# Final RMS norm of the second trunk: scheduling of the sum-of-squares passes around the last down-projection product

A Trainium2 kernel in Tile, reviewed for correctness before it was run.

## The reference

~~~python
import jax, jax.numpy as jnp
from jax import lax
import numpy as np
D_MODEL = 1024
BATCH = 1
SEQ = 1024
DEPTH = 1
DEC_BATCH = 1
DEC_SEQ = 1024
PAST_LEN = 128
N_META = 16
GRID_W = 64
HEAD_DIM = 64
N_Q_HEADS = 8
N_KV_HEADS = 2
ATTN_WIDTH = N_Q_HEADS * HEAD_DIM
KV_WIDTH = N_KV_HEADS * HEAD_DIM
LRU_WIDTH = D_MODEL - ATTN_WIDTH
LRU_BLOCKS = 8
LRU_BLOCK_W = LRU_WIDTH // LRU_BLOCKS
IN_WIDTH = ATTN_WIDTH + 2 * KV_WIDTH + 2 * LRU_WIDTH
CONV_W = 4
CONV_LEFT = 2
LRU_C = 8.0
ROPE_AXIS_DIM = HEAD_DIM // 2
ROPE_THETA = 10000.0
Q_BLOCK = 128
FFN_HIDDEN = -(-8 * D_MODEL // (3 * 256)) * 256
EPS = 1e-6
kernel_name = "hymba_griffin_axial_gqa_encoder"
def rms_norm(x, g):
    xf = x.astype(jnp.float32)
    y = xf * lax.rsqrt(jnp.mean(xf * xf, axis=-1, keepdims=True) + EPS)
    return (y * g.astype(jnp.float32)).astype(x.dtype)
def axial_rope_tables(n_tokens):
    n_rows = n_tokens // GRID_W
    row = jnp.repeat(jnp.arange(n_rows), GRID_W).astype(jnp.float32)
    col = jnp.tile(jnp.arange(GRID_W), n_rows).astype(jnp.float32)
    freqs = ROPE_THETA ** (-jnp.arange(0, ROPE_AXIS_DIM, 2, dtype=jnp.float32) / ROPE_AXIS_DIM)
    ang = jnp.concatenate([row[:, None] * freqs, col[:, None] * freqs], axis=-1)
    ang = jnp.concatenate([jnp.zeros((N_META, ang.shape[1]), jnp.float32), ang], axis=0)
    return jnp.cos(ang), jnp.sin(ang)
def rotate_half_split(xp, c, s):
    h = xp.shape[-1] // 2
    x1, x2 = xp[..., :h], xp[..., h:]
    c = c[None, :, None, :]
    s = s[None, :, None, :]
    return jnp.concatenate([x1 * c - x2 * s, x2 * c + x1 * s], axis=-1)
def apply_axial_rope(x, cos, sin):
    xf = x.astype(jnp.float32)
    hf = ROPE_AXIS_DIM // 2
    xr = rotate_half_split(xf[..., :ROPE_AXIS_DIM], cos[:, :hf], sin[:, :hf])
    xc = rotate_half_split(xf[..., ROPE_AXIS_DIM:], cos[:, hf:], sin[:, hf:])
    return jnp.concatenate([xr, xc], axis=-1).astype(x.dtype)
def gqa_attention(q, k, v):
    B, L = q.shape[0], q.shape[1]
    G = N_Q_HEADS // N_KV_HEADS
    q = (q * (HEAD_DIM ** -0.5)).reshape(B, L, N_KV_HEADS, G, HEAD_DIM)
    def block(qb):
        s = jnp.einsum('bqkgd,bskd->bkgqs', qb, k).astype(jnp.float32)
        p = jax.nn.softmax(s, axis=-1).astype(v.dtype)
        return jnp.einsum('bkgqs,bskd->bqkgd', p, v)
    o_meta = block(q[:, :N_META]).reshape(B, N_META, ATTN_WIDTH)
    n_real = L - N_META
    nb = n_real // Q_BLOCK
    q_real = jnp.moveaxis(q[:, N_META:].reshape(B, nb, Q_BLOCK, N_KV_HEADS, G, HEAD_DIM), 1, 0)
    o_real = lax.map(block, q_real)
    o_real = jnp.moveaxis(o_real, 0, 1).reshape(B, n_real, ATTN_WIDTH)
    return jnp.concatenate([o_meta, o_real], axis=1)
def centred_depthwise_conv(x, w, b):
    L = x.shape[1]
    xp = jnp.pad(x, ((0, 0), (CONV_LEFT, CONV_W - 1 - CONV_LEFT), (0, 0)))
    out = b
    for j in range(CONV_W):
        out = out + xp[:, j:j + L] * w[j]
    return out
def _lin_combine(e1, e2):
    a1, b1 = e1
    a2, b2 = e2
    return a1 * a2, a2 * b1 + b2
def rg_lru_bidirectional(x, w_a, b_a, w_x, b_x, lam):
    B, L, W = x.shape
    xf = x.astype(jnp.float32)
    xb = xf.reshape(B, L, LRU_BLOCKS, LRU_BLOCK_W)
    ga = jnp.einsum('blhi,dhij->dblhj', xb, w_a.astype(jnp.float32)).reshape(2, B, L, W)
    gx = jnp.einsum('blhi,dhij->dblhj', xb, w_x.astype(jnp.float32)).reshape(2, B, L, W)
    r = jax.nn.sigmoid(ga + b_a.astype(jnp.float32)[:, None, None, :])
    i = jax.nn.sigmoid(gx + b_x.astype(jnp.float32)[:, None, None, :])
    log_a = -LRU_C * jax.nn.softplus(-lam.astype(jnp.float32))[:, None, None, :] * r
    a = jnp.exp(log_a)
    u = jnp.sqrt(-jnp.expm1(2.0 * log_a)) * (i * xf[None])
    h_f = lax.associative_scan(_lin_combine, (a[0], u[0]), axis=1)[1]
    h_b = lax.associative_scan(_lin_combine, (a[1], u[1]), axis=1, reverse=True)[1]
    return (h_f + h_b).astype(x.dtype)
def trunk(x, meta_tokens, norm_mix_g, w_in, q_norm_g, k_norm_g, conv_w, conv_b,
          lru_w_a, lru_b_a, lru_w_x, lru_b_x, lru_lam, attn_out_g, lru_out_g, w_out,
          norm_ffn_g, w_gate_up, w_down, final_norm_g):
    B, n_tok = x.shape[0], x.shape[1]
    cos, sin = axial_rope_tables(n_tok)
    h = jnp.concatenate([jnp.broadcast_to(meta_tokens.astype(x.dtype)[None], (B, N_META, D_MODEL)), x], axis=1)
    L = h.shape[1]
    splits = np.cumsum([ATTN_WIDTH, KV_WIDTH, KV_WIDTH, LRU_WIDTH]).tolist()
    for l in range(DEPTH):
        xn = rms_norm(h, norm_mix_g[l])
        proj = xn @ w_in[l]
        q, k, v, lru_in, lru_gate = jnp.split(proj, splits, axis=-1)
        q = rms_norm(q.reshape(B, L, N_Q_HEADS, HEAD_DIM), q_norm_g[l])
        k = rms_norm(k.reshape(B, L, N_KV_HEADS, HEAD_DIM), k_norm_g[l])
        v = v.reshape(B, L, N_KV_HEADS, HEAD_DIM)
        q = apply_axial_rope(q, cos, sin)
        k = apply_axial_rope(k, cos, sin)
        attn_o = rms_norm(gqa_attention(q, k, v), attn_out_g[l])
        c = centred_depthwise_conv(lru_in, conv_w[l], conv_b[l])
        rec = rg_lru_bidirectional(c, lru_w_a[l], lru_b_a[l], lru_w_x[l], lru_b_x[l], lru_lam[l])
        lru_o = rms_norm(rec * jax.nn.gelu(lru_gate), lru_out_g[l])
        h = h + jnp.concatenate([attn_o, lru_o], axis=-1) @ w_out[l]
        xn = rms_norm(h, norm_ffn_g[l])
        g, u = jnp.split(xn @ w_gate_up[l], 2, axis=-1)
        h = h + (jax.nn.silu(g) * u) @ w_down[l]
    h = rms_norm(h, final_norm_g)
    return h[:, N_META:]
def setup_inputs(seed: int = 0) -> dict:
    key = jax.random.key(seed)
    ks = jax.random.split(key, 24)
    f32 = jnp.float32
    nrm = lambda k, shape, scale: scale * jax.random.normal(k, shape, f32)
    gain = lambda k, shape: 1.0 + 0.02 * jax.random.normal(k, shape, f32)
    u = jax.random.uniform(ks[14], (DEPTH, 2, LRU_WIDTH), f32, minval=0.9, maxval=0.999)
    s = u ** (1.0 / LRU_C)
    lru_lam = jnp.log(s) - jnp.log1p(-s)
    return {
        "x_prompt": jax.random.normal(ks[0], (BATCH, SEQ, D_MODEL), f32),
        "x_sample": jax.random.normal(ks[1], (DEC_BATCH, DEC_SEQ, D_MODEL), f32),
        "meta_tokens": nrm(ks[2], (N_META, D_MODEL), 1.0),
        "norm_mix_g": gain(ks[3], (DEPTH, D_MODEL)),
        "w_in": nrm(ks[4], (DEPTH, D_MODEL, IN_WIDTH), D_MODEL ** -0.5),
        "q_norm_g": gain(ks[5], (DEPTH, HEAD_DIM)),
        "k_norm_g": gain(ks[6], (DEPTH, HEAD_DIM)),
        "conv_w": nrm(ks[7], (DEPTH, CONV_W, LRU_WIDTH), CONV_W ** -0.5),
        "conv_b": nrm(ks[8], (DEPTH, LRU_WIDTH), 0.01),
        "lru_w_a": nrm(ks[9], (DEPTH, 2, LRU_BLOCKS, LRU_BLOCK_W, LRU_BLOCK_W), LRU_BLOCK_W ** -0.5),
        "lru_b_a": nrm(ks[10], (DEPTH, 2, LRU_WIDTH), 0.01),
        "lru_w_x": nrm(ks[11], (DEPTH, 2, LRU_BLOCKS, LRU_BLOCK_W, LRU_BLOCK_W), LRU_BLOCK_W ** -0.5),
        "lru_b_x": nrm(ks[12], (DEPTH, 2, LRU_WIDTH), 0.01),
        "lru_lam": lru_lam,
        "attn_out_g": gain(ks[15], (DEPTH, ATTN_WIDTH)),
        "lru_out_g": gain(ks[16], (DEPTH, LRU_WIDTH)),
        "w_out": nrm(ks[17], (DEPTH, D_MODEL, D_MODEL), D_MODEL ** -0.5),
        "norm_ffn_g": gain(ks[18], (DEPTH, D_MODEL)),
        "w_gate_up": nrm(ks[19], (DEPTH, D_MODEL, 2 * FFN_HIDDEN), D_MODEL ** -0.5),
        "w_down": nrm(ks[20], (DEPTH, FFN_HIDDEN, D_MODEL), FFN_HIDDEN ** -0.5),
        "final_norm_g": gain(ks[21], (D_MODEL,)),
    }
def reference(x_prompt, x_sample, meta_tokens, norm_mix_g, w_in, q_norm_g, k_norm_g, conv_w, conv_b,
              lru_w_a, lru_b_a, lru_w_x, lru_b_x, lru_lam, attn_out_g, lru_out_g, w_out,
              norm_ffn_g, w_gate_up, w_down, final_norm_g):
    weights = (meta_tokens, norm_mix_g, w_in, q_norm_g, k_norm_g, conv_w, conv_b,
               lru_w_a, lru_b_a, lru_w_x, lru_b_x, lru_lam, attn_out_g, lru_out_g, w_out,
               norm_ffn_g, w_gate_up, w_down, final_norm_g)
    y_prompt = trunk(x_prompt, *weights)
    y_sample = trunk(x_sample, *weights)
    return (y_prompt, y_sample)
_drawn_inputs = setup_inputs
def setup_inputs(seed=0):
    import zlib
    import numpy as np
    out = dict(_drawn_inputs(seed))
    spreads = {}
    factors = {'q_norm_g': 4.66,
     'k_norm_g': 4.675,
     'lru_b_a': 21.95,
     'lru_b_x': 8.0,
     'attn_out_g': 14.993,
     'lru_out_g': 15.025,
     'norm_ffn_g': 5.18,
     'final_norm_g': 7.489}
    for name, (base, spread) in spreads.items():
        noise = np.random.default_rng([zlib.crc32(name.encode()), seed]).standard_normal(out[name].shape)
        drawn = base * np.exp(spread * noise) if base else spread * noise
        out[name] = __import__('jax').numpy.asarray(drawn.astype(out[name].dtype))
    for name, factor in factors.items():
        out[name] = (out[name] * factor).astype(out[name].dtype)
    return out
~~~

## The kernel before

This version passed the check below.

Parts that the change does not touch are left out, as marked.

~~~python
import itertools
from contextlib import ExitStack
import concourse.bass as bass
import concourse.tile as tile
from concourse import mybir
from concourse._compat import with_exitstack
from concourse.masks import make_identity
F32 = mybir.dt.float32
F32R = mybir.dt.float32r
AF = mybir.ActivationFunctionType
ALU = mybir.AluOpType
AX = mybir.AxisListType
PSUM = bass.MemoryType.PSUM
P = 128
D = 1024
KD = D // P
NT = 1024
TT = NT // P
NM = 16
L = NT + NM
HD = 64
NH = 8
NKV = 2
LW = 512
CT = LW // P
HID = 2816
NHT = HID // P
EPS = 1e-6
LRU_C = 8.0
GU = (("P1", "B11"), ("P6", "T2"), ("P2", "B21"), ("P7", "T3"), ("P5", "T1"), ("P4", "T4"), ("P3", "B22"))
FIRST = {"A11": ("B11", "B12"), "A21": ("B11", "B12"), "A12": ("B21", "B22"), "A22": ("B21", "B22")}
DN = ("P1", "P2", "P4", "P5", "P7", "P6", "P3")
NC = NHT // 2
GELU_A = 0.044715
GELU_S = 0.7978845608028654
NEG = -3.0e38
# ... lines 37 to 41 left out
class Engine:
    COST = {
# ... lines 44 to 48 left out
    SYNC = 0.1
    WINDOW = 4096 / 1200.0
# ... lines 51 to 61 left out
    def __getattr__(self, op):
        fn = getattr(self.eng, op)
        def emit(*args, **kw):
# ... lines 65 to 69 left out
            outs = [out] + ([kw["accum_out"]] if "accum_out" in kw else [])
            ins = [a for a in aps if not any(a is o for o in aps[:1])]
            start = plan.ready(ins, outs)
            if op == "dma_start":
# ... lines 74 to 84 left out
            if self.kind == "act":
                cost += 0.05 * hasattr(kw.get("bias"), "ap") + 0.14 * hasattr(kw.get("scale"), "ap")
                sq = AF.Sqrt in args
                if sq != self.sqrt and (sq or op == "activation"):
                    cost += 1.28
                    self.sqrt = sq
# ... lines 91 to 103 left out
class Plan:
    LEAD = 0.3
# ... lines 106 to 130 left out
    def meet(a, b):
        if a[0] >= b[1] or b[0] >= a[1] or a[2] >= b[3] or b[2] >= a[3]:
            return False
        if a[5] == 1 and b[5] == 1:
# ... lines 135 to 141 left out
    def ready(self, ins, outs):
        t = 0.0
        for aps, k in ((ins, 0), (outs, 1)):
            for ap in aps:
# ... lines 146 to 148 left out
                d = self.tiles.get(tile.name)
                if d is None:
                    if k:
                        t = max(t, self.slot_free(tile))
# ... lines 153 to 179 left out
    def tick(self, us=0.0):
        self.now += us
        for e in list(self.tasks):
            if e[0] <= self.now + 1e-6:
                end, self.end = self.end, 0.0
                self.depth += 1
                try:
                    wait = next(e[1])
                    e[0] = max(self.now + 0.05, self.end - self.LEAD) if wait is None else self.now + wait
                except StopIteration:
                    self.tasks.remove(e)
                self.depth -= 1
                self.end = max(self.end, end)
    def live(self, *gs):
        return any(e[1] is g for e in self.tasks for g in gs)
    def idle(self):
        self.now = max(self.now, min(e[0] for e in self.tasks))
# ... lines 197 to 206 left out
def hymba_kernel(ctx, tc, ins, outs, dbg=None):
# ... lines 208 to 214 left out
    sb = ctx.enter_context(tc.tile_pool(name="sb", bufs=1))
    ctx.enter_context(tc.manual_schedule())
    def slot(tag, shape, dt=F32, name=None):
        if tag == "rope":
            return sm.tile(shape, dt, tag=tag, name=name, bufs=1)
        return sb.tile(shape, dt, tag=tag, name=name or tag)
    def fv(ap):
        return ap.bitcast(F32)
    def dump(name, ap):
        if dbg is not None and name in dbg:
            sync.dma_start(out=dbg[name], in_=ap)
    idf = sb.tile([P, P], F32, name="idf")
    make_identity(nc, idf)
    ones2 = sb.tile([P, 2], F32, name="ones2")
    dve.memset(ones2, 1.0)
    negh = sb.tile([P, TT], F32, name="negh")
    dve.memset(negh, -0.5)
    sm = ctx.enter_context(tc.tile_pool(name="sm", bufs=4))
    ps = ctx.enter_context(tc.tile_pool(name="ps", bufs=1, space=PSUM))
    dr = ctx.enter_context(tc.tile_pool(name="dr", bufs=1, space=bass.MemoryType.DRAM))
    ropeC = {n: sb.tile([P, TT, HD], F32, name="ropeC" + n) for n in "qk"}
    ropeS = {n: sb.tile([P, TT, HD], F32, name="ropeS" + n) for n in "qk"}
    gk_b = sb.tile([P, HD], F32, name="gk_b")
    meta_lru = sb.tile([P, CT, NM], F32, name="meta_lru")
    convw = sb.tile([P, CT, 4], F32, name="convw")
    convb = sb.tile([P, CT], F32, name="convb")
    hb_a = sb.tile([P, 2, CT], F32, name="hb_a")
    hb_x = sb.tile([P, 2, CT], F32, name="hb_x")
    c2 = sb.tile([P, 2, CT], F32, name="c2")
    c2n = sb.tile([P, 2, CT], F32, name="c2n")
    c2d = sb.tile([P, 2, CT], F32, name="c2d")
    g_att = sb.tile([P, CT], F32, name="g_att")
    g_lru = sb.tile([P, CT], F32, name="g_lru")
    kmeta = sb.tile([NM, P], F32, name="kmeta")
    vmeta = sb.tile([NM, NKV, P], F32R, name="vmeta")
    pk = sb.tile([P, 2, 2, 4 * NM], F32, name="pk")
# ... lines 251 to 315 left out
    def rstd(src_ss, n, width, cols=1):
        ms = sm.tile([P, cols], F32, tag=f"ms{cols}", name="ms")
        pool.tensor_scalar(ms[:n], src_ss, 1.0 / width, EPS, ALU.mult, ALU.add)
        r = sm.tile([P, cols], F32, tag=f"rs{cols}", name="rs")
        pool.tensor_tensor(r[:n], ms[:n], negh[:n, :cols], ALU.pow)
        return r
    class WStream:
# ... lines 323 to 339 left out
        def split(self, hi=None, lo=None):
# ... lines 341 to 344 left out
            raw = self.raw.pop(i)
            hi = slot(f"wh{(i + self.odd) % 2}", [P, 4, 256], F32R, name="whi") if hi is None else hi
            lo = slot(f"wl{(i + self.odd) % 2}", [P, 4, 256], F32R, name="wlo") if lo is None else lo
            if self.hi_dve and 4 <= i < 10:
                dve.tensor_copy(hi, raw)
# ... lines 350 to 373 left out
    S_Q = [f"s{i}" for i in range(4)]
    S_Z = [f"s{i}" for i in range(4, 8)]
    S_K, S_C, S_CH, S_CL, S_XIN, S_GW, S_GR = (f"s{i}" for i in range(10, 17))
    w_in = ins["w_in"][0]
    w_out = ins["w_out"][0]
    def norm_task(src, dst, g_b, n):
        ss = sm.tile([P, 1], F32, tag="ss", name="ss")
# ... lines 381 to 412 left out
    def p1_begin(T, b):
# ... lines 414 to 423 left out
        for c0 in (0, 256):
            for kh in range(2):
                items.append([(slice(0, 256), wcols(w_in, kh, c0, 256))])
        T.ws = WStream(items, lambda i: pool if b or i > 1 else dve, True, b)
        T.xa, T.xb = (("XH0", "XL0"), ("XH1", "XL1"))[::1 if b == 0 else -1]
        T.xs = [None] * 4
        T.g = sm.tile([P, D], F32, tag="rope", name="gmix", bufs=1)
# ... lines 431 to 435 left out
    XT_TAGS, XN_TAGS = [S_CH, S_CL] + S_Q[0:2], [S_XIN, S_GW] + S_Q[2:4]
# ... lines 437 to 439 left out
    def xnorm(T, t):
        T.xn[t] = slot(XN_TAGS[t % 4], [P, D], name="xn")
        yield from norm_task(T.xt.pop(t), T.xn[t], T.g, P)
        if t + 4 < TT:
            xload(T, t + 4)
    def xload_all(T, ts):
        for t in ts:
            if t in (4, 5):
                if t == 4:
# ... lines 449 to 453 left out
    def xnorm_all(T, ts, mk):
        for t in ts:
            ss = sm.tile([P, 2], F32, tag="ssf", name="ssx")
# ... lines 457 to 465 left out
            T.xdone.add(t)
    def xtrans_all(T, hf, ts, mk, gap):
        for t in ts:
            while t not in T.xdone:
                yield
# ... lines 471 to 474 left out
    def p1(T, b):
        st = ExitStack()
        ps_a = st.enter_context(tc.tile_pool(name="ps_a", bufs=1, space=PSUM))
        T.tset, T.ti = (0, 1, 2), 0
        def bank(tag, shape, name):
            return (ps_a if tag[0] == "a" else ps).tile(shape, F32, tag=tag, name=name)
# ... lines 481 to 486 left out
        def next_t():
            t = last_t.get(T.tset[(T.ti + 1) % len(T.tset)])
            return 0.0 if t is None else plan.last.get(t.name, 0.0) - plan.now
        T.bank, T.bank_t = bank, bank_t
        ws, xs = T.ws, T.xs
# ... lines 492 to 496 left out
        def norm_rope(ps, dst, C, S, nt, H, tmp, done, then=None):
# ... lines 498 to 503 left out
            ss = sm.tile([P, nt * H], F32, tag=f"ssh{nt * H}", name="ssh")
# ... lines 505 to 549 left out
        def q_ropes():
            while (0, 0) not in r_done or b == 0 and live(rp):
                yield
            yield from q_rope(0, 0, rope_tmp(lambda: slot(S_GR, [P, D], name="ropet")))
            while live(*lru_tasks):
                yield
            for qc, t, j in ((1, 0, 0), (0, 2, 6), (1, 2, 13), (0, 4, 20), (1, 4, 27), (0, 6, 35), (1, 6, 43)):
                while (qc, t) not in r_done or T.n_sub < j:
                    yield
                yield from q_rope(qc, t, rope_tmp(lambda: sm.tile([P, D], F32, tag="rope", name="ropet", bufs=1)))
# ... lines 560 to 566 left out
        def kv_meta_post(kp):
# ... lines 568 to 575 left out
            ss = sm.tile([P, NKV], F32, tag="ssh2", name="ssh")
# ... lines 577 to 612 left out
        NB_ = L + NT
        B_ = {}
# ... lines 615 to 679 left out
        def lru_task(ct):
            while b == 0 and live(lr):
                yield
            live_c[ct] = spawn(conv_task(ct))
            while live(live_c[ct]) or T.n_g < ct:
                yield
            if ct == 0:
                while T.n_mm < 1 or b == 1 and live(T.after):
                    yield
                lru_buffers()
# ... lines 690 to 702 left out
            for i, (d, c0, c1) in enumerate([(0, 0, NM), (0, NM, NM + 512), (0, NM + 512, L),
                                             (1, NM + 512, L), (1, NM, NM + 512)]):
                if ct and i == 0:
                    while ct - 1 not in live_f or live(live_f[ct - 1]):
                        yield
                if ct and i == 3:
                    while ct - 1 not in live_r or live(live_r[ct - 1]):
                        yield
                while ct == CT - 1 and i > 3 and live(live_g[ct][i - 3]):
# ... lines 712 to 721 left out
            yield
            while ct == 0 and (T.n_kv == 0 or live(*r0_tasks)):
                yield
            rec = sm.tile([P, NT], F32, tag="rope", name="rec", bufs=1)
# ... lines 726 to 757 left out
        NPIN = len(lin_chunks)
        lru_tasks = []
        T.n_g = T.n_mm = T.n_kv = 0
        class LruMM:
# ... lines 762 to 807 left out
            def rest(self, pins=range(NPIN)):
# ... lines 809 to 811 left out
                for ais in (pins, range(NPIN, NPIN + 2)):
                    for kh in range(2):
                        for ai in ais:
                            self.piece(ai, kh)
                        if kh == 0 and ais is not pins:
                            ws.split()
                            ws.load()
# ... lines 819 to 891 left out
        else:
            second = [tuple(slot(tag, [P, 4, 256], F32R, name="wkv") for tag in tags)
                      for tags in (("s6", "s7"), ("s3", "s5"))]
            early = spawn(split_task(second))
            mm0 = LruMM(0, first)
        mm0.rest(() if b == 0 else range(NPIN))
        if b == 1:
            finish(early)
            ktmp = sm.tile([P, 4, 2, P], F32, tag="rope", name="kropet", bufs=1)
# ... lines 901 to 909 left out
        def z_task():
            while live(T.k_task) or not T.go:
                yield
            zw = T.zw = [slot(t, [P, CT, NT], F32R, name="zw") for t in T.xa]
# ... lines 914 to 983 left out
    def attention(T, b):
# ... lines 985 to 988 left out
        S = s_st.enter_context(tc.tile_pool(name="ps_s", bufs=1, space=PSUM)).tile([P, 3, 512], F32, name="S")
        dve.memset(S[:, 2, 346:348], NEG)
        n_op = [0]
        def out_block(aw, wt, t, c0, n, r):
# ... lines 993 to 995 left out
            for ct in range(CT):
                a_h, a_l = aw(ct)
                w_h, w_l = wt(ct)
                mm3(op, a_h, a_l, w_h, w_l, ct == 0, ct == CT - 1)
                if ct < CT - 1 and (n == 512 or ct == 1):
                    yield
            dve.scalar_tensor_tensor(T.h[:, t, cs_], op, r(), T.h[:, t, cs_], ALU.mult, ALU.add)
# ... lines 1003 to 1016 left out
        def out_l():
# ... lines 1018 to 1026 left out
            spawn(splits((0, 1)))
            while live(T.z_task) or plan.ready([T.zs[:]], []) > plan.now:
                yield
            sp = bank("d1", [P, TT, 2], "sp")
            for t in range(TT):
                pe.matmul(sp[:, t, :], lhsT=T.zs[:, t * P:(t + 1) * P], rhs=ones2, start=True, stop=True)
            ssl = sm.tile([P, TT], F32, tag="ssl", name="ssl")
# ... lines 1034 to 1049 left out
        pt_b = []
        p_tags = [S_GR, "s4", "s5", "s6"]
        mt = slot(S_K, [P, 4, 256], F32R, name="mt")
        vp = mt[:, 0:2].rearrange("p a (b c) -> p a b c", b=2)
# ... lines 1054 to 1083 left out
        NSUB = 4 * NH * 2
# ... lines 1085 to 1095 left out
        KC = [(0, 348), (347, 348), (694, 346)]
# ... lines 1097 to 1107 left out
        def rowmax(j):
            nm_t[j] = sm.tile([P, 1], F32, tag="m3", name="m3")
            dve.tensor_reduce(nm_t[j], S[:, :, :347], AX.XY, ALU.max, negate=True)
        def expo(j):
# ... lines 1112 to 1114 left out
            ssum = sm.tile([P, 1], F32, tag="ssum", name="ssum")
            act.activation(pt.rearrange("p (a b) -> p a b", a=3), S[:, :, :347], AF.Exp, bias=nm, accum_out=ssum)
            p_t[j] = (pt, ssum)
        def normalise(j):
            pt, ssum = p_t[j]
            r = sm.tile([P, 1], F32, tag="rsum", name="rsum")
# ... lines 1121 to 1177 left out
        def a_prep(qb):
            while T.n_l < (3 + qb % 2) * TT or T.a_done < qb - 1 or T.n_at < qb * NH + 4:
                yield
            at = at_t[qb]
# ... lines 1182 to 1202 left out
        def out_a(qb):
            ah, al = a_t[qb]
            rs = []
            def ra(s):
                if not rs:
# ... lines 1208 to 1213 left out
                    ssa = sm.tile([P, 2], F32, tag="ssa", name="ssa")
# ... lines 1215 to 1238 left out
        T.hd = dr.tile([P, TT, D], F32, name=f"hd{b}")
        T.ad = dr.tile([P, 2, 2, NHT // 2, 512], F32, name=f"ad{b}")
        def x2norm(t, g2):
            while T.a_done < X2_OUT[t] or T.n_sub < X2_SUB[t] or not g2 or T.x2_busy or 60 <= T.n_sub and T.n_prep < 4 * CT:
                yield
            T.x2_busy = True
# ... lines 1245 to 1250 left out
        def x2norms():
            g2 = []
            for t in range(TT):
                spawn(x2norm(t, g2))
            while T.a_done < 1 or live(T.ropes):
                yield
            g = sm.tile([P, D], F32, tag="rope", name="gffn", bufs=1)
# ... lines 1258 to 1260 left out
        def ffn_start():
            while T.a_done < 3 or 62 <= T.n_sub and T.n_prep < 4 * CT:
                yield
            T.ffn_begin()
        X = T.X = {}
# ... lines 1266 to 1269 left out
        def x_alloc(n, tags, at=0, both=None):
            tl = both if both is not None else slot(tags[0], [P, 2, 4, 512], F32R, name="x" + n)
            X[n] = (tl[:, 0], [(0, tl[:, 1])])
        def x_trans(n, q, src):
# ... lines 1274 to 1283 left out
        def x_side():
# ... lines 1285 to 1322 left out
            for q in range(4):
                b11, b21, b12, b22 = blocks(q)
                t23 = slot(("s6", "s2")[q % 2], [P, 2, 512], name="t23")
                dve.tensor_tensor(t23[:, 1], b22, b12, ALU.subtract)
                dve.tensor_tensor(t23[:, 0], t23[:, 1], b11, ALU.add)
# ... lines 1328 to 1355 left out
        for j in range(-1, NSUB + 2):
# ... lines 1357 to 1364 left out
            if j == 2:
                assert next(T.q1, None) is None
                pt_b.extend(slot(t, [P, 2, TT, 256], F32R, name="pt") for t in T.xb)
                for part in range(2):
# ... lines 1369 to 1398 left out
        for step in filler:
            tick()
            if next(T.side, False) is False and step is False:
                plan.idle()
        T.out_done = True
        while not T.x_go:
            if next(T.side) is False:
                plan.idle()
            tick()
        finish(ffn_t)
        s_st.close()
    def ffn_stream(T, b):
        wgu, wdn = ins["w_gate_up"][0], ins["w_down"][0]
        ring = (f"wl{1 - b}", "rope", S_CH, S_CL, "s0", "s3", "s1")
        raw_tags = ("wr0", "wr1", f"wh{b}", f"wh{1 - b}")
        trun_tags = ("s4", "s6", S_XIN, S_C, "s2", S_GW)
        T.units = [("gu", p, 0) for p in FIRST] + [("gu", p, t) for t in range(1, NHT) for p, _ in GU] + [("dn", p, c) for p in DN for c in range(NC)]
        cap = len(ring) - 1
# ... lines 1417 to 1423 left out
        A = T.A = {}
# ... lines 1425 to 1471 left out
        def prep_gu(p, t):
# ... lines 1473 to 1482 left out
            src = {"P1": a11, "P2": a12, "P4": a22, "P7": a21, "A11": a11, "A21": a21, "A12": a12, "A22": a22}.get(p)
            if src is None:
                src = sums[t][:, p != "P5"]
            ops[("gu", p, t)] = split(src, pool, 4)
# ... lines 1487 to 1534 left out
        def prep_dn_lo(p, c):
# ... lines 1536 to 1539 left out
            if p in ("P2", "P6", "P3"):
                if c % 2 or c == NC - 1:
                    freed.add((p, c - c % 2))
            elif p in ("P4", "P5"):
                freed.add((p, c))
        n_lo = [0]
        def lows(n):
            while n_lo[0] < min(n, T.n_prep2):
                u = T.units[n_lo[0]]
                if u[0] == "dn":
                    prep_dn_lo(*u[1:])
                n_lo[0] += 1
            load()
        T.n_prep2 = 0
        T.no_rope = False
        def prep(n):
            while T.n_prep2 < len(T.units):
                u = T.units[T.n_prep2]
                need = 1 if u[0] == "gu" else 2
                out = sum(1 if x[0] == "gu" else 2 for x in T.units[n:T.n_prep2])
                if out + need > cap:
                    break
                if T.before_prep(u) is False:
                    break
                (prep_gu if u[0] == "gu" else prep_dn)(*u[1:])
                T.n_prep2 += 1
                load()
            lows(n + 2)
        T.before_prep = lambda u: u[1:] == ("A11", 0)
        load()
        prep(0)
        T.prep_ops = prep
    def ffn(T, b, nxt):
        out = outs[b]
        st = ExitStack()
        ps_d = st.enter_context(tc.tile_pool(name="ps_d", bufs=3, space=PSUM))
        mk_d = Banks(lambda sh, nm: ps_d.tile(sh, F32, tag="d", name=nm), 3)
        units, ops, A = T.units, T.ops, T.A
        T.x_mk = mk_d
        side = T.side
        PB = (("t0", "t1", "t2", "d0"), ("d1", None, None, None))
        def bank(s, i, name):
            tag = PB[s][i]
            return mk_d([P, 512], name) if tag is None else ps.tile([P, 512], F32, tag=tag, name=name)
        st_t = {}
        def gu_post(p, t, bk):
            v = st_t[t]
            if p == "P1":
                act.copy(v.p1, bk)
            elif p == "P6":
                dve.tensor_tensor(v.u2, bk, v.p1, ALU.add)
            elif p == "P2":
                if t == 1:
                    need("T4", 2)
                v.th = slot(S_C, [P, 2, 512], name="th")
                act.activation(v.th[:, 0], bk, AF.Tanh, scale=0.5)
                dve.scalar_tensor_tensor(v.th[:, 0], v.th[:, 0], 1.0, bk, ALU.add, ALU.mult)
            elif p == "P7":
                v.wc = slot("s2", [P, 2, 512], name="wc")
                dve.tensor_tensor(v.wc[:, 0], bk, v.p1, ALU.add)
            elif p == "P5":
                if t == 1:
                    need("T4", 4)
                v.a = slot((S_XIN, S_GW)[t % 2], [P, 2, 512], name="act")
                dve.tensor_tensor(v.a[:, 1], bk, v.wc[:, 0], ALU.add)
            elif p == "P4":
                dve.tensor_tensor(v.a[:, 0], v.wc[:, 0], bk, ALU.subtract)
                dve.scalar_tensor_tensor(v.a[:, 0], v.th[:, 0], 0.5, v.a[:, 0], ALU.mult, ALU.mult)
            else:
                dve.tensor_tensor(v.wc[:, 1], bk, v.u2, ALU.add)
                act.activation(v.th[:, 1], v.wc[:, 1], AF.Tanh, scale=0.5)
                dve.scalar_tensor_tensor(v.th[:, 1], v.th[:, 1], 1.0, v.wc[:, 1], ALU.add, ALU.mult)
                dve.scalar_tensor_tensor(v.a[:, 1], v.th[:, 1], 0.5, v.a[:, 1], ALU.mult, ALU.mult)
                sync.dma_start(out=T.ad[:, :, t % 2, t // 2, :], in_=v.a)
        BANK = {"P1": 0, "P2": 0, "P6": 1, "P7": 1, "P5": 2, "P3": 2, "P4": 3}
        def gu_unit(p, t):
            xn = dict(GU)[p]
            if p == "P1":
                v = st_t[t] = Trunk()
                v.bk = {}
                if t == 1:
                    need("T4", 3)
                pu = slot(("s6", S_GR)[t % 2], [P, 2, 512], name="p1u2")
                v.p1, v.u2 = pu[:, 0], pu[:, 1]
            v = st_t[t]
            i = BANK[p]
            first = i not in v.bk
            if first:
                v.bk[i] = bank(t % 2, i, "gu")
            bk = v.bk[i]
            need(xn, 4)
            wh, wl = ops.pop(("gu", p, t))
            xh, xls = T.X[xn]
            for k in range(4):
                k0, xl = next((k0, x) for k0, x in xls if k0 <= k < k0 + x.shape[1])
                mm3(bk, wh[:, k], wl[:, k], xh[:, k], xl[:, k - k0], first and k == 0, k == 3, not first)
                if t == 1 and k < 3:
                    next(side, None)
            gu_post(p, t, bk)
        def gu_first(p):
            n = tuple(FIRST).index(p)
            if n == 0:
                st_t[0] = Trunk()
                st_t[0].bk = [bank(0, i, "gu") for i in range(4)]
            v = st_t[0]
            wh, wl = ops.pop(("gu", p, 0))
            for half, xn in enumerate(FIRST[p]):
                need(xn, 4)
                xh, xls = T.X[xn]
                bk = v.bk[2 * half + n % 2]
                for k in range(4):
                    k0, xl = next((k0, x) for k0, x in xls if k0 <= k < k0 + x.shape[1])
                    mm3(bk, wh[:, k], wl[:, k], xh[:, k], xl[:, k - k0], n < 2 and k == 0, n >= 2 and k == 3)
                    next(side, None)
                if n == 2 and half == 0:
                    v.a = slot("s5", [P, 2, 512], name="act")
                if n == 2:
                    act.activation(v.a[:, half], bk, AF.Tanh, scale=0.5)
                    dve.scalar_tensor_tensor(v.a[:, half], v.a[:, half], 1.0, bk, ALU.add, ALU.mult)
                elif n == 3:
                    dve.scalar_tensor_tensor(v.a[:, half], v.a[:, half], 0.5, bk, ALU.mult, ALU.mult)
            if n == 1:
                T.b12_free = True
            if n == 3:
                sync.dma_start(out=T.ad[:, :, 0, 0, :], in_=v.a)
        xa, xb = T.xa, T.xb
        def a_load(i, j, c0, tile, at, n):
            sync.dma_start(out=tile[:, at:at + n], in_=T.ad[:, i - 1, j - 1, c0:c0 + n, :])
            for c in range(n):
                A[i, j, c0 + c] = tile[:, at + c]
        last = NHT - 1
        hold = {}
        def gu_hook(p, t):
            if t == last - 1 and p == "P7":
                T.trun_tile(0)
            if t < last:
                return
            if p == "P1":
                a_load(1, 1, 0, slot(xb[0], [P, 8, 512], name="aA"), 0, 8)
                T.trun_tile(2)
            elif p == "P6":
                hold["B"] = slot(xb[1], [P, 8, 512], name="aB")
                a_load(1, 1, 8, hold["B"], 0, 2)
            elif p == "P2":
                hold["C"] = slot(xa[0], [P, 8, 512], name="aC")
                T.trun_tile(4)
            elif p == "P7":
                hold["D"] = slot(xa[1], [P, 8, 512], name="aD")
            elif p == "P5":
                v4 = slot("V", [P, 4, 512], name="aV")
                w, s7 = (slot(x, [P, 2, 512], name="aS") for x in (f"wl{b}", "s7"))
                hold["V"] = v4
                a_load(1, 2, 0, w, 0, 2)
                a_load(1, 2, 2, s7, 0, 2)
            elif p == "P3":
                for c in (6, 8, 10):
                    T.trun_tile(c)
                a_load(1, 1, 10, hold["B"], 2, 1)
                k4, s5 = (slot(x, [P, 2, 512], name="aS") for x in (S_K, "s5"))
                a_load(1, 2, 4, k4, 0, 2)
                a_load(1, 2, 6, s5, 0, 1)
                a_load(1, 2, 7, hold["V"], 0, 4)
                h = T.h = slot("H", [P, TT, D], name="h")
                for t_ in range(TT):
                    sync.dma_start(out=h[:, t_, :], in_=T.hd[:, t_, :])
                a_load(2, 2, 0, hold["C"], 0, 8)
                a_load(2, 2, 8, hold["B"], 3, 3)
                a_load(2, 1, 0, hold["D"], 0, 8)
                a_load(2, 1, 8, hold["B"], 6, 2)
                a_load(2, 1, 10, s5, 1, 1)
        C = {"P1": ((1, 1, 1), (1, 2, 1), (2, 1, 1), (2, 2, 1)), "P2": ((1, 1, 1),), "P3": ((1, 2, 1),),
             "P4": ((2, 1, -1),), "P5": ((1, 2, 1), (2, 2, 1)), "P6": ((1, 2, 1), (2, 1, 1), (2, 2, 1)),
             "P7": ((2, 1, 1), (2, 2, 1))}
        adds = []
        banks = {}
        def add(p, q, i, l, sign, bk):
            hs = T.h[:, 2 * q + i - 1, (l - 1) * 512:l * 512]
            dve.tensor_tensor(hs, hs, bk, ALU.add if sign > 0 else ALU.subtract)
        def dn_unit(p, c):
            n = DN.index(p)
            if c == 0:
                banks[n] = [bank(n % 2, q, "dn") for q in range(4)]
            (sh, sl), (th, tl) = ops.pop(("dn", p, c))
            due = -(-len(adds) // (NC - c)) if p != "P3" else min(2, len(adds))
            for q in range(4):
                mm3(banks[n][q], sh[:, q], sl[:, q], th, tl, c == 0, c == NC - 1)
                if q % 2 and due:
                    due -= 1
                    adds.pop(0)()
            if c == NC - 1:
                assert not adds
                for q in range(4):
                    for i, l, sign in C[p]:
                        adds.append(lambda q=q, i=i, l=l, sign=sign, bk=banks[n][q]: (add(p, q, i, l, sign, bk), T.h_adds.add((p, q, i, l))))
        T.h_adds = set()
        def final_sq(t, hf, junk):
            if hf == 0:
                ssf[t] = sm.tile([P, 2], F32, tag="ssf", name="ssf")
            cs_ = slice(hf * 512, hf * 512 + 512)
            act.activation(junk[:, cs_], T.h[:, t, cs_], AF.Square, accum_out=ssf[t][:, hf:hf + 1])
        def final(t):
            h = T.h
            ss = ssf[t]
            pool.tensor_tensor(ss[:, 0:1], ss[:, 0:1], ss[:, 1:2], ALU.add)
            r = rstd(ss[:, 0:1], P, D)
            yield
            for cs_ in (slice(0, 512), slice(512, D)) if nxt is None and t == TT - 2 else (slice(0, D),):
                dve.scalar_tensor_tensor(h[:, t, cs_], h[:, t, cs_], r, gf_b[:, cs_], ALU.mult, ALU.mult)
                sync.dma_start(out=out[t * P:(t + 1) * P, cs_], in_=h[:, t, cs_])
            yield
        ssf = {}
        XORD, XN_T = (0, 2, 3, 4, 5, 1), ("s4", "s6", S_XIN, S_C, "s2", S_GW)
        def nxt_begin():
            p1_begin(nxt, b + 1)
            junk = slot(S_GR, [P, D], name="junk")
            sync.dma_start(out=nxt.g, in_=bcast_rows(ins["norm_mix_g"][0]))
            for i, t in enumerate(XORD):
                nx_load(t, i)
            xs_alloc(nxt, 0)
            xs_alloc(nxt, 1)
            nxt.xdone = set()
            nxt.nx = [spawn(nx_norm(XORD[i::2], junk), 4.0 + i) for i in range(2)]
            nxt.tr = spawn(nx_trans(junk))
        def nx_load(t, i):
            nxt.xn[t] = slot(XN_T[i], [P, D], name="xn")
            sync.dma_start(out=nxt.xn[t], in_=nxt.x[t * P:(t + 1) * P, :])
        def nx_norm(ts, junk):
            for t in ts:
                ss = sm.tile([P, 1], F32, tag="ss", name="ss")
                act.activation(junk, nxt.xn[t], AF.Square, accum_out=ss)
                yield
                r = rstd(ss, P, D)
                yield
                dve.scalar_tensor_tensor(nxt.xn[t], nxt.xn[t], r, nxt.g, ALU.mult, ALU.mult)
                yield
                nxt.xdone.add(t)
        def nx_trans(junk):
            while not T.d_free:
                yield
            for t in XORD + (6, 7):
                while t not in nxt.xdone:
                    yield
                for hf in range(2):
                    while mk_d.wait() > 0.1:
                        yield mk_d.wait()
                    trans_half(mk_d, nxt.xn[t], nxt.xs, NM + t * P, P, hf)
                    yield 0.6
                if t in (0, 2):
                    nx_load(6 + t // 2, XORD.index(t))
                if t == 2:
                    nxt.nx.append(spawn(nx_norm((6, 7), junk), 3.0))
        T.d_free = False
        cur = [0]
        def need(name, n):
            while T.x_in[name] < n:
                next(side)
        guards = {("gu", "P1", 1): ("T4", 1), ("gu", "P6", 1): ("T1", 1), ("gu", "P2", 1): ("T1", 2)}
        def before_prep(u):
            if u in guards:
                if u == units[cur[0]]:
                    need(*guards[u])
                elif T.x_in[guards[u][0]] < guards[u][1]:
                    return False
            if u[0] == "dn" and u[1] == "P1":
                return (1, 1, u[2]) in A
            if nxt is not None and u[0] == "dn":
                if u[1:] == ("P6", NC - 3):
                    T.no_rope = True
                if u[1:] == ("P3", 1):
                    nxt_begin()
            return True
        T.before_prep = before_prep
        def finals(ts, need, junk):
            for t in ts:
                while not need(t):
                    yield
                for hf in range(2):
                    final_sq(t, hf, junk)
                yield
                yield from final(t)
        for n, (kind, p, i) in enumerate(units):
            cur[0] = n
            if n == len(FIRST) + 5:
                for _ in side:
                    pass
            T.prep_ops(n)
            assert T.n_prep2 > n
            if p in FIRST:
                gu_first(p)
            elif kind == "gu":
                gu_unit(p, i)
                gu_hook(p, i)
            else:
                dn_unit(p, i)
                if p == "P3" and not T.d_free and not adds:
                    T.d_free = True
                    if nxt is None:
                        gf_b = slot(S_GR, [P, D], name="gfin")
                        sync.dma_start(out=gf_b, in_=bcast_rows(ins["final_norm_g"]))
                        odd = spawn(finals(range(1, TT, 2), lambda t: True, slot("s4", [P, D], name="junk")), 3.0)
        while adds:
            adds.pop(0)()
            tick()
        if nxt is not None:
            nxt.ws.load()
            nxt.ws.load()
            nxt.ws.split()
            nxt.ws.split()
            nxt.ws.load()
            nxt.ws.load()
            finish(nxt.tr)
            gf_b = slot(S_GR, [P, D], name="gfin")
            sync.dma_start(out=gf_b, in_=bcast_rows(ins["final_norm_g"]))
            junk = slot("s2", [P, D], name="junk")
            nxt.after = spawn(finals(range(TT), lambda t: True, junk), 4.0)
        else:
            spawn(finals(range(0, TT, 2), lambda t: True, slot("s6", [P, D], name="junk")))
            drain()
        st.close()
    trunks = [Trunk(), Trunk()]
    for b, T in enumerate(trunks):
        T.ffn_begin = lambda T=T, b=b: ffn_stream(T, b)
    T = trunks[0]
    p1_begin(T, 0)
    xload(T, 0)
    sync.dma_start(out=T.g, in_=bcast_rows(ins["norm_mix_g"][0]))
    T.ws.load()
    T.ws.load()
    xload(T, 1)
    T.xm = slot(S_C, [P, D], name="xm")
    sync.dma_start(out=T.xm[:NM], in_=ins["meta_tokens"])
    for t in range(2, 4):
        xload(T, t)
    T.nx = [spawn(xnorm(T, 0))]
    finish(T.nx[0])
    T.ws.split()
    T.ws.load()
    for b in range(2):
        p1(trunks[b], b)
        attention(trunks[b], b)
        ffn(trunks[b], b, trunks[1] if b == 0 else None)
_INS = ['meta_tokens', 'norm_mix_g', 'w_in', 'q_norm_g', 'k_norm_g', 'conv_w', 'conv_b',
        'lru_w_a', 'lru_b_a', 'lru_w_x', 'lru_b_x', 'lru_lam', 'attn_out_g', 'lru_out_g', 'w_out',
        'norm_ffn_g', 'w_gate_up', 'w_down', 'final_norm_g']
def rope_tables():
    import numpy as np
    freqs = 10000.0 ** (-np.arange(0, 32, 2, dtype=np.float64) / 32.0)
    t = np.arange(NT)
    row = (t // 64)[:, None] * freqs
    col = (t % 64)[:, None] * freqs
    c = np.concatenate([np.cos(row), np.cos(row), np.cos(col), np.cos(col)], axis=1)
    s = np.concatenate([-np.sin(row), np.sin(row), -np.sin(col), np.sin(col)], axis=1)
    return np.stack([c, s]).astype(np.float32)
def build(inputs, dbg_shapes=None):
    import numpy as np
    import concourse.bacc as bacc
    nc = bacc.Bacc("TRN2", target_bir_lowering=False, num_devices=1)
    arrays, ins = {}, {}
    def put(name, a):
        a = np.ascontiguousarray(a)
        arrays[name] = a
        return nc.dram_tensor(name, a.shape, mybir.dt.from_np(a.dtype), kind="ExternalInput").ap()
    xs = [put("in_x_prompt", inputs["x_prompt"]), put("in_x_sample", inputs["x_sample"])]
    ins["x"] = [a[0] for a in xs]
    for n in _INS:
        ins[n] = put("in_" + n, inputs[n])
    ins["rope"] = put("in_rope", rope_tables())
    outs = [nc.dram_tensor(f"out_{i}", (1, NT, D), F32, kind="ExternalOutput").ap()[0] for i in range(2)]
    dbg = {n: nc.dram_tensor(n, s, F32, kind="ExternalOutput").ap() for n, s in (dbg_shapes or {}).items()}
    with tile.TileContext(nc) as tc:
        hymba_kernel(tc, ins, outs, dbg)
    return nc, arrays
def kernel(**inputs):
    from concourse.bass_utils import run_bass_kernel_spmd
    nc, arrays = build(inputs)
    r = run_bass_kernel_spmd(nc, [arrays], core_ids=[0])
    return tuple(r.results[0][f"out_{i}"] for i in range(2))
~~~

## The change

The last Winograd product of the down projection, P3, adds only into columns 512 to 1023 of the even token tiles. The left halves of those tiles are therefore final once the P6 adds are out. For the last trunk the change starts a background task that squares and sums these left halves on ScalarE while TensorE still works on P3, so only the right halves remain afterwards. The statistics of the even tiles get their own small tag, and the scratch tile of the even tiles is taken earlier and shared by the new task and the closing one.

~~~diff
--- before.py
+++ after.py
@@ -1733,9 +1733,9 @@
                         adds.append(lambda q=q, i=i, l=l, sign=sign, bk=banks[n][q]: (add(p, q, i, l, sign, bk), T.h_adds.add((p, q, i, l))))
         T.h_adds = set()
         def final_sq(t, hf, junk):
             if hf == 0:
-                ssf[t] = sm.tile([P, 2], F32, tag="ssf", name="ssf")
+                ssf[t] = sm.tile([P, 2], F32, tag="ssf" if nxt is not None or t % 2 else "sse", name="ssf")
             cs_ = slice(hf * 512, hf * 512 + 512)
             act.activation(junk[:, cs_], T.h[:, t, cs_], AF.Square, accum_out=ssf[t][:, hf:hf + 1])
         def final(t):
             h = T.h
@@ -1813,11 +1813,17 @@
             for t in ts:
                 while not need(t):
                     yield
                 for hf in range(2):
-                    final_sq(t, hf, junk)
+                    if hf or t not in ssf:
+                        final_sq(t, hf, junk)
                 yield
                 yield from final(t)
+        def lefts(ts, junk):
+            for t in ts:
+                if t not in ssf:
+                    final_sq(t, 0, junk)
+                yield
         for n, (kind, p, i) in enumerate(units):
             cur[0] = n
             if n == len(FIRST) + 5:
                 for _ in side:
@@ -1836,8 +1842,10 @@
                     if nxt is None:
                         gf_b = slot(S_GR, [P, D], name="gfin")
                         sync.dma_start(out=gf_b, in_=bcast_rows(ins["final_norm_g"]))
                         odd = spawn(finals(range(1, TT, 2), lambda t: True, slot("s4", [P, D], name="junk")), 3.0)
+                        junk = slot("s6", [P, D], name="junk")
+                        spawn(lefts(range(0, TT, 2), junk), 6.0)
         while adds:
             adds.pop(0)()
             tick()
         if nxt is not None:
@@ -1852,9 +1860,9 @@
             sync.dma_start(out=gf_b, in_=bcast_rows(ins["final_norm_g"]))
             junk = slot("s2", [P, D], name="junk")
             nxt.after = spawn(finals(range(TT), lambda t: True, junk), 4.0)
         else:
-            spawn(finals(range(0, TT, 2), lambda t: True, slot("s6", [P, D], name="junk")))
+            spawn(finals(range(0, TT, 2), lambda t: True, junk))
             drain()
         st.close()
     trunks = [Trunk(), Trunk()]
     for b, T in enumerate(trunks):
~~~

## The check

The check is the build for the chip, then a run in the instruction-level simulator with its race detector on. The run must end, and the outputs must be finite and agree with the reference within bounds. The ways it can end:

A. it passes
B. a data race: two accesses to the same memory (SBUF, PSUM or DRAM) that nothing orders, a PSUM bank conflict among them
C. a semaphore race: a wait that different increments can meet, or an increment or clear that is not ordered with a wait and can change what the wait sees
D. deadlock or hang: instructions wait on each other for ever, whether the build finds the cycle, the simulator stops, or the run times out
E. NaN or inf turns up in an output or on the way
F. wrong values: finite, but they differ from the reference by more than the check allows
G. a read of memory that was never written or still holds another tile's data, or an access out of bounds
H. the build refuses the kernel: no space, an operand or instruction that the hardware rules do not allow, or a check of the builder such as low-precision accumulation
I. the chip stops the program with an error

## The review, before the run

**Is the left half final when `lefts` reads it?** `C["P3"]` is `((1, 2, 1),)`. `add` writes `T.h[:, 2 * q + i - 1, (l - 1) * 512:l * 512]`, which here is tiles 0, 2, 4, 6, columns 512:1024.
- `lefts` is spawned under `p == "P3" and not T.d_free and not adds`.
- P6 leaves 4 × 3 = 12 adds and P3 retires `min(2, len(adds))` per unit, so the list empties after P3 c=5.
- Every add into columns 0:512 has then been emitted on VectorE. Tile orders the ScalarE read after it.
- The later P3 adds touch other bytes of the same tile. Safe.

**Statistics tiles.** In the last trunk, even tiles use `sse` and odd tiles use `ssf`.
- `sm` has `bufs=4`, and there are four even and four odd tiles.
- All four even statistics may stay live from `lefts` until the closing task without waiting for a slot. On one shared tag, four held evens would have starved the odd task; the separate tag removes that.
- Trunk 0 has `nxt is not None`, keeps `ssf` throughout and never spawns `lefts`.

**Both columns written once before `final` reads them.** `finals` runs `if hf or t not in ssf`.
- If `lefts` did half 0, `finals` does only half 1. If not, it does both, and `lefts` later skips that tile.
- `final_sq` sets `ssf[t]` before its activation, and neither generator yields between the test and the call.
- Odd tiles are not in `ssf` beforehand, and `ssf = {}` is made per trunk. Neither a missed column nor a double count is possible.
- The in-place scaling in `final` follows half 1, which follows half 0 on the same tile.

**Scratch tile in `s6`, now taken during P3.** Earlier holders include `p1u2`, `t23` and the down-projection run tiles (`trun_tags`).
- Trunk 0 reuses this tag earlier still: `nxt_begin`, called while (P3, 1) is prepared, loads `XN_T[1] = "s6"`.
- That version passed, so likely no run tile in `s6` is touched after that point. The new reuse comes after P3 c=5.
- `ring` and `raw_tags` do not contain `s6`, and the late `a_load` destinations do not either.
- The odd task's scratch is in `s4`, a different slot.
- Both users of this scratch write it on ScalarE only, and nobody reads it.

**Deadlock.** The schedule is manual. Each new activation waits on earlier VectorE adds and on release of the old `s6` tile, whose last access is already emitted. `lefts` has four steps and no waiting loop, so `drain()` ends.

**Python scope.** `junk` is bound in the same branch as `gf_b`, which the closing path already needed. The helpers take it as a parameter.

**Numerics.** The same two 512-wide sums are added by the same GpSimd instruction. Only the time of the first one moves.

**PSUM.** The change adds no bank or matmul. `lefts` reads and writes SBUF only.

**Least trusted place: SBUF room.** The new tag costs four small slots, about 128 bytes per partition if each is padded to 32.
- The visible allocations are roughly 60 KB for the `s*` slots, 64 KB or slightly more for `XH*`/`XL*`, 32 KB for `H`, 24 KB for `w*`, 8 KB for `V`, 8 KB for the rope tables and 4 KB for `rope`. Several KB of constants and statistics come on top.
- This is close to the roughly 208 KiB usable that the Trainium skill's SBUF page gives for trn2, and part of the allocation is not shown.
- The large slots come in 4 KB steps, and the code spends small tags freely (`ssl`, `ssa`, `ssum`, `rsum`). A remainder under 128 bytes is unlikely but cannot be excluded.

A second, smaller doubt is the omitted preparation code for trunk 1. It would likely have to use `s6` late in P3 only there, and nothing shown suggests it.

Chances: A 89%, B 1%, C 1%, D 2%, E 0.5%, F 1%, G 1.5%, H 4%, I 0%.

Forecast: A

## The result

The version passed the check. It also gave the right result on a Trainium2 chip.

## An earlier try

An earlier version of this change read memory that it had not written, or went out of bounds:

~~~text
RuntimeError: Attempt to read data for sbuf tensor ssf_21791 (id: 2149) accessed memory that's uninitialized
~~~

From that version to this one:

~~~diff
--- before.py
+++ after.py
@@ -1814,19 +1814,20 @@
                 while not need(t):
                     yield
                 for hf in range(2):
                     if hf or t not in ssf:
                         final_sq(t, hf, junk)
                 yield
                 yield from final(t)
         def lefts(ts, junk):
             for t in ts:
-                final_sq(t, 0, junk)
+                if t not in ssf:
+                    final_sq(t, 0, junk)
                 yield
         for n, (kind, p, i) in enumerate(units):
             cur[0] = n
             if n == len(FIRST) + 5:
                 for _ in side:
                     pass
             T.prep_ops(n)
             assert T.n_prep2 > n
             if p in FIRST:
@@ -1837,19 +1838,19 @@
             else:
                 dn_unit(p, i)
                 if p == "P3" and not T.d_free and not adds:
                     T.d_free = True
                     if nxt is None:
                         gf_b = slot(S_GR, [P, D], name="gfin")
                         sync.dma_start(out=gf_b, in_=bcast_rows(ins["final_norm_g"]))
                         odd = spawn(finals(range(1, TT, 2), lambda t: True, slot("s4", [P, D], name="junk")), 3.0)
                         junk = slot("s6", [P, D], name="junk")
-                        spawn(lefts(range(0, TT, 2), junk), 14.0)
+                        spawn(lefts(range(0, TT, 2), junk), 6.0)
         while adds:
             adds.pop(0)()
             tick()
         if nxt is not None:
             nxt.ws.load()
             nxt.ws.load()
             nxt.ws.split()
             nxt.ws.split()
             nxt.ws.load()
~~~

## Which parts matter

Each of these was run through the same check:

- the change without its part at lines 1737 to 1737 (from `ssf[t] = sm.tile([P, 2], F32, tag="ssf", name="ssf")`) of the kernel before: deadlocked ("DeadlockException: Deadlock detected! / Tile ssf_21765 (needed by I-21766, InstActivation from kernel.py::102) is waiting for a slot of tag 'ssf' (without tag= or offset=, a tile's tag is its name) of pool 'sm' (bufs=4); all of that tag's slots are held by ssf_21722, ssf_21727, ssf_21735, ssf_21750. / If the tiles on a line above must be live at the same time, raise bufs= for their tag or give some of them another tag.")

## Why

The review's forecast holds. The change moves one activation earlier in four tiles, and it relies on three conditions in particular.

**The data is final.** Even tiles are `2 * q + i - 1` with `i = 1`.
- The only adds into their left halves are those of the entries `(1, 1, 1)` in `C`, under P1 and P2.
- `lefts` is spawned only at `p == "P3" and not T.d_free and not adds`. P6 leaves 4 × 3 = 12 adds and P3 retires two per unit, so the list is empty after c = 5.
- The adds P3 queues at `c == NC - 1` touch columns 512 to 1023 of the even tiles, which of the two squares only the half-1 one reads. The closing `finals` task is spawned after `while adds:` has emptied the list.

**There are enough statistics slots.** `sm` has `bufs=4`.
- Each even tile's statistic, once written by `lefts`, stays live until the closing task has squared the right half and GpSimd has combined the two columns and, in `rstd`, read the sum.
- That can be four live even tiles, plus one for the odd task, which handles one tile at a time. On one tag that is five against four.
- The run with the old `tag="ssf"` line put back deadlocked: `ssf_21765` waits for a slot and four other tiles hold all of them.
- In code order the holders come first and the waiter, an `InstActivation`, after them. With one odd tile at most, at least three holders must be even tiles.
- An even holder is released only after its half-1 `act.activation` and the `pool.tensor_tensor` in `final`. As long as the closing task has not reached that tile, those come after the waiter in code, and the activation sits behind it on ScalarE. The waiter then waits for a holder whose release is queued behind the waiter itself.
- The printed line `tag="ssf" if nxt is not None or t % 2 else "sse"` leaves `sse` with exactly four tiles for four slots, and in the last trunk's final norm `ssf` serves the odd ones alone. Which trips the numbered tiles belong to is not shown.

**Each statistic has one owner.** `final_sq(t, 0, junk)` both allocates `ssf[t]` and writes column 0.
- `finals` does half 1 and then yields. Only after that does `final` bind `ss = ssf[t]` and read both columns.
- The earlier try called `final_sq(t, 0, junk)` in `lefts` without a test, with a start delay of 14.0. If `lefts` reaches a tile in that yield, the dictionary entry becomes a new tile with only column 0 written, and `ss[:, 1:2]` is read unwritten.
- That run stopped on `ssf_21791`, `accessed memory that's uninitialized`. This yield is the only window in the printed code that gives that result.
- `if t not in ssf` in `lefts` closes it: whichever task comes first allocates, and the other skips half 0. The matching test `if hf or t not in ssf` in `finals` keeps a finished column 0 from being thrown away.

**What the evidence does not settle.** The guard and the shorter delay, 6.0, came in together. By the printed code the guard alone closes this window, since it holds for any interleaving at the yields. The guard with 14.0, and the delay of 6.0 without the guard, are not run. The tool text of the earlier try names neither the reading instruction nor the column; those are inferred. The move of the `s6` scratch tile into P3 rests on the pass, because the preparation code for the run tiles is left out. Whether the move saves time is not shown.

## On a chip

The version also gave the right result on a Trainium2 chip, so for that run nothing about correctness stayed open. The simulator pass by itself says nothing about whether ScalarE on the chip finishes the left halves under P3's matmuls: the delays 3.0 and 6.0 are constants passed to `spawn` while the kernel is built, and no timing is shown.

## The review in hindsight

The review was right. Two steps decided it.

It counted live statistics: "On one shared tag, four held evens would have starved the odd task; the separate tag removes that." The run without the tag change deadlocked on exactly that tag.

It also followed both interleavings of the two tasks: "If not, it does both, and `lefts` later skips that tile." The earlier try lacked that skip and read an unwritten statistic.

Its least trusted place, SBUF room, was a fair doubt given the allocations left out, and the build closed it.

The description of the change, not the review, was looser than the code. It says the left halves of the even tiles are "final once the P6 adds are out". In `C` only P1 and P2 write `(1, 1)`, so they are final once P2's adds have been retired. The conclusion does not change, because the spawn condition comes later than both.

## What to carry to other kernels

When a change moves part of a step earlier, count how many of its small result tiles are now live at once, together with other users of the same tag, and compare with `bufs`. Here five against four deadlocked, and a tag of their own for the even tiles cured it. When two generator tasks may both create the same per-tile entry, test every interleaving at each `yield`, in particular one task replacing the entry after the other has filled it and before it is read. Let a test on the entry decide who creates it; a start delay alone does not order the tasks for every timing.
